# A change to a kernel

A Trainium2 kernel in raw Bass. Each change is traced through the code before it is run; then its result is given, and at the end why.

## The inputs

From the reference program:

~~~python
D_MODEL = 1024
BATCH = 1
SEQ = 1024
DEPTH = 1
DN_HEAD_DIM = 64
DN_WIDTH = D_MODEL // 4
DN_HEADS = DN_WIDTH // DN_HEAD_DIM
DN_CONV = 4
DN_CHUNK = 64
AT_HEAD_DIM = 64
AT_WIDTH = D_MODEL // 2
AT_HEADS = AT_WIDTH // AT_HEAD_DIM
WINDOWS = ((128, 1), (512, 4), (2048, 16))
AT_BLOCK = 128
N_BUCKETS = 32
MAX_DISTANCE = 2048
CV_WIDTH = D_MODEL // 4
CV_KERNEL = 31
MIX_WIDTH = DN_WIDTH + AT_WIDTH + CV_WIDTH
N_IN = 4 * DN_WIDTH + 2 * DN_HEADS + 3 * AT_WIDTH + 2 * CV_WIDTH
N_GROUPS = 4
EXPERTS_PER_GROUP = 8
N_EXPERTS = N_GROUPS * EXPERTS_PER_GROUP
TOP_K = 2
D_EXPERT = D_MODEL // 2
MOE_BLOCK = 128
NEG_INF = -1e30
EPS = 1e-6
kernel_name = 'hymba_style_deltanet_dilated_conformer_hmoe'
_drawn_inputs = setup_inputs
def setup_inputs(seed: int = 0) -> dict:
    key = jax.random.key(seed)
    ks = jax.random.split(key, 24)
    L = DEPTH
    def nrm(k, shape, scale):
        return jax.random.normal(k, shape, jnp.float32) * scale
    dt = jnp.exp(jax.random.uniform(ks[5], (L, DN_HEADS), minval=math.log(1e-3), maxval=math.log(1e-1)))
    return {
        'x': nrm(ks[0], (BATCH, SEQ, D_MODEL), 1.0),
        'norm_mix': 1.0 + nrm(ks[1], (L, D_MODEL), 0.02),
        'w_in': nrm(ks[2], (L, D_MODEL, N_IN), D_MODEL ** -0.5),
        'dn_conv': nrm(ks[3], (L, DN_CONV, 3 * DN_WIDTH), DN_CONV ** -0.5),
        'dn_a_log': jnp.log(jax.random.uniform(ks[4], (L, DN_HEADS), minval=1.0, maxval=16.0)),
        'dn_dt_bias': dt + jnp.log(-jnp.expm1(-dt)),
        'dn_out_norm': 1.0 + nrm(ks[6], (L, DN_HEAD_DIM), 0.02),
        'at_q_norm': 1.0 + nrm(ks[7], (L, AT_HEAD_DIM), 0.02),
        'at_k_norm': 1.0 + nrm(ks[8], (L, AT_HEAD_DIM), 0.02),
        'rel_bias': nrm(ks[9], (N_BUCKETS, AT_HEADS), 0.5),
        'cv_dw': nrm(ks[10], (L, CV_KERNEL, CV_WIDTH), CV_KERNEL ** -0.5),
        'cv_dw_bias': nrm(ks[11], (L, CV_WIDTH), 0.02),
        'cv_ln_g': 1.0 + nrm(ks[12], (L, CV_WIDTH), 0.02),
        'cv_ln_b': nrm(ks[13], (L, CV_WIDTH), 0.02),
        'w_out': nrm(ks[14], (L, MIX_WIDTH, D_MODEL), MIX_WIDTH ** -0.5),
        'norm_ffn': 1.0 + nrm(ks[15], (L, D_MODEL), 0.02),
        'router_group_w': nrm(ks[16], (L, D_MODEL, N_GROUPS), D_MODEL ** -0.5),
        'router_group_b': nrm(ks[17], (L, N_GROUPS), 0.01),
        'router_expert_w': nrm(ks[18], (L, D_MODEL, N_EXPERTS), D_MODEL ** -0.5),
        'router_expert_b': nrm(ks[19], (L, N_EXPERTS), 0.01),
        'ex_gate': nrm(ks[20], (L, N_EXPERTS, D_MODEL, D_EXPERT), D_MODEL ** -0.5),
        'ex_up': nrm(ks[21], (L, N_EXPERTS, D_MODEL, D_EXPERT), D_MODEL ** -0.5),
        'ex_down': nrm(ks[22], (L, N_EXPERTS, D_EXPERT, D_MODEL), D_EXPERT ** -0.5),
    }
def setup_inputs(seed=0):
    import zlib
    import numpy as np
    out = dict(_drawn_inputs(seed))
    spreads = {}
    factors = {'dn_out_norm': 12.251,
     'at_q_norm': 8.0,
     'at_k_norm': 6.009,
     'cv_ln_g': 11.572,
     'cv_ln_b': 4.465,
     'router_group_b': 17.519,
     'router_expert_b': 12.344,
     'norm_ffn': 3.178}
    for name, (base, spread) in spreads.items():
        noise = np.random.default_rng([zlib.crc32(name.encode()), seed]).standard_normal(out[name].shape)
        drawn = base * np.exp(spread * noise) if base else spread * noise
        out[name] = jnp.asarray(drawn.astype(out[name].dtype))
    for name, factor in factors.items():
        out[name] = (out[name] * factor).astype(out[name].dtype)
    return out
~~~

## The kernel

This version passes the check below. Parts that the changes do not touch are left out, as marked.

~~~python
import math
from contextlib import ExitStack
import numpy as np
import concourse.bass as bass
from concourse import mybir
F32 = mybir.dt.float32
U32 = mybir.dt.uint32
ALU = mybir.AluOpType
ACT = mybir.ActivationFunctionType
AX = mybir.AxisListType
P = 128
SEQ = 1024
D = 1024
TILES = SEQ // P
# ... lines 15 to 17 left out
DN_HEADS, HD = 4, 64
DN_W = DN_HEADS * HD
DN_TAPS = 4
AT_HEADS = 8
AT_W = AT_HEADS * HD
# ... lines 23 to 26 left out
N_BUCKETS, MAX_DISTANCE = 32, 2048
# ... lines 28 to 31 left out
NREL = SEQ + P
LEVELS = 7
C_ID, C_TRI, C_ONE, C_NEG, C_LVL = 0, P, 2 * P, 3 * P, 4 * P
# ... lines 35 to 43 left out
NCONST = C_EJ + 256
# ... lines 45 to 52 left out
P_LNB = P_LNG + 2
# ... lines 54 to 60 left out
NPARAM = P_RBIAS + GROUPS + EXPERTS
# ... lines 62 to 77 left out
def distance_constants():
# ... lines 79 to 85 left out
    rows = np.zeros((N_BUCKETS + 1, NREL), np.float32)
    rows[bucket, np.arange(NREL)] = 1.0
    rows[N_BUCKETS] = np.where(reach > 0, np.log(np.maximum(reach, 1)), NEG)
    return rows
# ... lines 90 to 99 left out
STEPS = projection_steps()
# ... lines 101 to 103 left out
WGROUPS = [(O_CU, 512), (0, 512), (512, 520), (1032, 512), (1544, 512), (2056, 512)]
GW = 520
DN_PIECES = (["split", "ss", "qkn", "norm", "gram", "inv1"]
# ... lines 107 to 127 stand in the diff
    for phase in range(beside_v, phases):
        i, k = divmod(phase, DN_LAG)
        at = (phase - beside_v) / (phases - beside_v)
        if i:
            pieces.append((("dn", i - 1, k + DN_LAG), at))
        if i < TILES:
            pieces.append((("dn", i, k), at + 0.5 / (phases - beside_v)))
    out = []
    for t in range(TILES):
        out.append(("v", t))
        out += [("dn", 0, k) for k in range(t * beside_v // TILES, (t + 1) * beside_v // TILES)]
    total, done = sum(c for _, c in attention), 0
    for event, cost in attention:
        while pieces and pieces[0][1] * total <= done:
            out.append(pieces.pop(0)[0])
# ... lines 143 to 150 stand in the diff
    with ctx:
        def sem(name):
            return ctx.enter_context(nc.semaphore(name))
        arena = ctx.enter_context(nc.sbuf_tensor("arena", [P, 53200], F32))
        ps = ctx.enter_context(nc.psum_tensor("ps", [P, 8, 512], F32))
        def cut(at, *dims):
            size = int(np.prod(dims))
            flat = arena[:, at:at + size]
            if len(dims) == 1:
                return flat
            names = "abcd"[:len(dims)]
            return flat.rearrange("p (%s) -> p %s" % (" ".join(names), " ".join(names)),
                                  **{n: d for n, d in zip(names[1:], dims[1:])})
        A, B, C, DV, E, F, G, H, I, J = 0, 8192, 16512, 24704, 28800, 34964, 41108, 43220, 45328, 47376
        hT = cut(A, KC, SEQ)
        wb = cut(B, 2, KC, GW)
        x_all = cut(C, TILES, D)
        qkT = cut(C, 2, 4, SEQ)
        v_tok = cut(DV, TILES, AT_W)
        dpad = cut(E, 6, SEQ + 3)
        dconv = cut(F, 6, SEQ)
        zg = cut(G, TILES, DN_W)
        ab = cut(G + 2048, TILES, 8)
        ypad = cut(H, 2, SEQ + 30)
        yc = cut(I, 2, SEQ)
        mixT_cv = yc
        cst = cut(J, NCONST)
        par = cut(J + NCONST, NPARAM)
        K = J + NCONST + NPARAM
        gate32 = cut(K, 9, 32)
        K += 9 * 32
        small = cut(K, 64)
        K += 64
        junk = cut(K, D)
        stage = cut(K + D, 2, AT_W)
        sqb = cut(K + 2 * D, AT_W)
        assert K + 2 * D + AT_W <= 53200
# ... lines 188 to 197 stand in the diff
        At = cut(E + 2048, 4, P)
        qkD = [cut(at, 4, P) for at in (E + 2560, A + 4864)]
        AM = cut(E + 3072, 2, 4, P)
        T = cut(E + 4096, 4, P)
        Tt = [cut(at, 4, P) for at in (E + 4608, A + 5376)]
        Xs = cut(E + 5120, 4, P)
# ... lines 204 to 224 stand in the diff
        padded = cut(r0, TILES, 8)
        gtop = cut(r0 + 64, TILES, 8)
        gtop_i = cut(r0 + 128, TILES, 8).bitcast(U32)
# ... lines 228 to 242 left out
        before = cut(r0 + 1664, TILES, EXPERTS)
# ... lines 244 to 250 left out
        r1 = A + 6144
# ... lines 252 to 266 left out
        tok_t = cut(r1 + 1000, 2)
        dst_i = cut(r1 + 860, 2).bitcast(U32)
        W = [cut(E, 3 * KC * DE), cut(C, 3 * KC * DE)]
# ... lines 270 to 276 stand in the diff
        actT = cut(A + 1024, FC, P)
        ys = cut(K, 2, D)
        fx = cut(B, TILES, D)
        fy = [cut(at, TILES, D) for at in (C, C + 8192)]
        x2_dram = nc.dram_tensor("x2_rows", [SEQ, D], F32).ap()
        h2_dram = nc.dram_tensor("h2_rows", [SEQ, D], F32).ap()
        y_dram = nc.dram_tensor("expert_rows", [2 * SEQ, D], F32).ap()
        ident = cst[:, C_ID:C_ID + P]
# ... lines 285 to 291 left out
        g_col, beta, t1, t2, t3, Gc, Gtot, eG, ekd = (gate32[:, n, :] for n in range(9))
        ss = small[:, 0:8]
        rs = small[:, 8:16]
# ... lines 295 to 302 stand in the diff
        dss = small[:, 40:48]
        drs = small[:, 56:64]
        egl_all = t3
        negG = t2
        def bc_h(col, n=HD):
            return col.unsqueeze(2).to_broadcast([P, col.shape[1], n])
        def bc_f(mat, n):
            return mat.unsqueeze(1).to_broadcast([P, n, mat.shape[1]])
        def flipped(ap):
            dims = [list(d) for d in ap.ap]
            step, n = dims[-1]
            dims[-1] = [-step, n]
            return bass.AP(tensor=ap.tensor, offset=ap.offset + step * (n - 1), ap=dims)
        bias_dram = nc.dram_tensor("bias_by_distance", [AT_HEADS, NREL], F32).ap()
# ... lines 317 to 330 left out
        slab_in = [sem(f"slab_in{n}") for n in range(2)]
        pads_zero = sem("pads_zero")
        proj_done = sem("proj_done")
# ... lines 334 to 356 left out
        s_scores = sem("s_scores")
        s_max = sem("s_max")
        s_exp = sem("s_exp")
        s_turn = sem("s_turn")
# ... lines 361 to 369 stand in the diff
        d_pool = sem("d_pool")
        w_out_in = sem("w_out_in")
        ffn_in = sem("ffn_in")
# ... lines 373 to 455 left out
        def pe_at(i, mark):
            return PE_ORDER.index((i, mark)) + 1
        def act_at(i, mark):
            return ACT_ORDER.index((i, mark)) + 1
        def dve_at(i, mark):
            return DVE_ORDER.index((i, mark)) + 1
        def pool_at(i, mark):
            return POOL_ORDER.index((i, mark)) + 1
        TURNS = []
# ... lines 465 to 473 stand in the diff
        first_turn = {}
        last_turn = {}
# ... lines 476 to 481 stand in the diff
        @block.sync
        def _(sp):
            sp.dma_start(cst, a["constants"]).then_inc(consts_in, 16)
            for t in range(TILES):
                sp.dma_start(x_all[:, t, :], a["x"][t * P:(t + 1) * P, :]).then_inc(x_in[t], 16)
            for g, (c0, width) in enumerate(WGROUPS):
                if g >= 2:
                    sp.wait_ge(proj_done, group_end[g - 2])
                sp.dma_start(wb[:, g % 2, :, 0:width],
                             a["w_in"][:, c0:c0 + width].rearrange("(k p) n -> p k n", p=P)).then_inc(w_in_sem[g % 2], 16)
                if g == 0:
                    sp.dma_start(tabE[0:N_BUCKETS + 1, :], a["distances"]).then_inc(onehot_in, 16)
            sp.wait_ge(proj_done, len(STEPS))
# ... lines 495 to 508 stand in the diff
            sp.dma_start(router, a["router"].rearrange("(k p) n -> p k n", p=P)).then_inc(ffn_in, 16)
            for t in range(2):
                sp.dma_start(xs[:, t, :], a["x"][t * P:(t + 1) * P, :]).then_inc(xs_in[t], 16)
# ... lines 512 to 524 left out
            for t in range(TILES):
# ... lines 526 to 528 left out
                sp.dma_start(h2_dram[t * P:(t + 1) * P, :], h2s[:, t % 2, :]).then_inc(h2_out[t % 2], 16)
# ... lines 530 to 563 left out
            for t in range(TILES):
                for c in range(2):
                    sp.dma_start(fy[c][:, t, :], y_dram[c * SEQ + t * P:c * SEQ + (t + 1) * P, :]).then_inc(final_in[t], 16)
# ... lines 567 to 571 left out
        def _(pe):
            mm, tr = nc.tensor.matmul, nc.tensor.transpose
# ... lines 574 to 597 left out
            def project(n):
# ... lines 599 to 619 left out
                last.then_inc(proj_done, 1)
            for n in range(FIRST_V):
# ... lines 622 to 638 left out
                if n == FIRST_QK + 7:
# ... lines 640 to 642 left out
                    mm(ps[:, 6, 32:64], ones, g_col, start=True, stop=True).then_inc(cv_mean, 1)
            D0, D1, D2, PV, TB = 0, 1, 2, 3, 4
            def dn(i, k):
# ... lines 646 to 675 left out
                elif piece == "gram":
                    pe.wait_ge(d_act, act_at(i, "norm"))
                    for h in range(4):
                        rows = slice(HD * (h % 2), HD * (h % 2) + HD)
# ... lines 680 to 743 left out
                elif piece == "emit":
# ... lines 745 to 748 left out
                    for h in range(4):
                        mm(ps[:, D1, h * HD:(h + 1) * HD], qkD[i % 2][:, h, :], vn[:, h * HD:(h + 1) * HD], start=True, stop=True)
                    for pair in range(2):
                        cols = slice(pair * P, (pair + 1) * P)
                        last = mm(ps[:, D0, pair * P:(pair + 1) * P], kd[i % 2][:, cols], vn[:, cols], start=True, stop=True)
                    last.then_inc(d_pe, 1)
                elif piece == "out":
# ... lines 756 to 758 left out
                    for pair in range(2):
                        last = tr(ps[:, D2, pair * P:(pair + 1) * P], o1[:, pair * P:(pair + 1) * P], ident)
                    last.then_inc(d_pe, 1)
            idx = 0
            for ev in SCHEDULE:
                if ev[0] == "v":
                    project(FIRST_V + ev[1])
# ... lines 766 to 812 stand in the diff
            pe.wait_ge(d_act, len(ACT_ORDER))
            pe.wait_ge(cv_out, 2)
            def out_rows(t):
                if t >= 2:
# ... lines 817 to 823 stand in the diff
                pe.wait_ge(h2_done, t + 1)
                if t:
                    pe.wait_ge(h2T_done, t)
                for k in range(KC):
                    last = tr(ps[:, 4 + k // 4, (k % 4) * P:(k % 4 + 1) * P], h2s[:, t % 2, k * P:(k + 1) * P], ident)
                last.then_inc(h2_turned, 1)
            def logits_of(t):
# ... lines 831 to 837 left out
                for k in range(KC):
                    last = mm(ps[:, 6, 0:36], h2T[:, t % 2, k, :], router[:, k, :], start=(k == 0), stop=(k == KC - 1))
                last.then_inc(logit_mm, 1)
            def ranks_of(t):
# ... lines 842 to 845 left out
                mm(ps[:, 6, 64:96], tri, hots[:, t, :], start=True, stop=False)
                last = mm(ps[:, 6, 64:96], ones, before[:, t, :], start=False, stop=True)
                if t == TILES - 1:
                    mm(ps[:, 6, 96:128], ones, hots[:, t, :], start=True, stop=False)
                    last = mm(ps[:, 6, 96:128], ones, before[:, t, :], start=False, stop=True)
                last.then_inc(rank_mm, 1)
            def list_of(t):
                for m in (2 * t, 2 * t + 1):
# ... lines 854 to 860 stand in the diff
                        stage_of(t - behind)
            def turn_rows(slot, u, pair):
                pe.wait_ge(rows_in[u], 16 * (pair + 1))
                at_least(pe, rowsT_a, slot)
                at_least(pe, rowsT_v, slot)
                for k in range(KC):
                    last = tr(ps[:, k // 4, (k % 4) * P:(k % 4 + 1) * P], hg[:, u, k * P:(k + 1) * P], ident)
                last.then_inc(rows_turned, 1)
            def gate_up(slot, u, pair):
# ... lines 870 to 873 left out
                for k in range(KC):
                    mm(ps[:, 2, :], hgT[:, u, k, :], w_gate[u][:, k, :], start=(k == 0), stop=(k == KC - 1))
                for k in range(KC):
                    last = mm(ps[:, 3, :], hgT[:, u, k, :], w_up[u][:, k, :], start=(k == 0), stop=(k == KC - 1))
                last.then_inc(gu_mm, 1)
            def turn_act(slot):
                pe.wait_ge(act_done, slot + 1)
                at_least(pe, actT_done, slot)
                for k in range(FC):
                    last = tr(ps[:, 4, k * P:(k + 1) * P], act_g[:, k * P:(k + 1) * P], ident)
# ... lines 884 to 906 left out
        def _(v):
            tt, ts, stt = nc.vector.tensor_tensor, nc.vector.tensor_scalar, nc.vector.scalar_tensor_tensor
            nc.vector.memset(ypad[:, :, 0:30], 0.0)
            nc.vector.memset(dpad[:, :, 0:3], 0.0).then_inc(pads_zero, 1)
            def take_hT(t):
                for half in range(2):
                    v.wait_ge(hT_turned, 2 * t + half + 1)
                    k0 = 4 * half
                    tt(hT[:, k0:k0 + 4, t * P:(t + 1) * P], ps[:, 2 * (t % 2) + half, :].rearrange("p (k n) -> p k n", k=4),
                       bc_h(par[:, P_GMIX + k0:P_GMIX + k0 + 4], P), ALU.mult).then_inc(hT_done, 1)
# ... lines 917 to 920 left out
            for n, (g, kind, c, m) in enumerate(STEPS):
                if kind == "glu":
                    v.wait_ge(proj_done, n + 1)
# ... lines 924 to 958 left out
            nc.vector.reciprocal(junk, junk).then_inc(cv_varsb, 1)
# ... lines 960 to 964 left out
            tt(zg.rearrange("p t (h d) -> p (t h) d", d=HD), zg.rearrange("p t (h d) -> p (t h) d", d=HD),
               bc_f(par[:, P_ON:P_ON + HD], TILES * DN_HEADS), ALU.mult).then_inc(zg_done, 1)
# ... lines 967 to 975 left out
            for j in range(16):
# ... lines 977 to 995 left out
                if j < 8:
                    ts(ss2[:, j % 2, :], ss2[:, j % 2, :], HD * EPS, None, ALU.add).then_inc(qk_ss, 1)
                else:
                    ts(ss2[:, j % 2, :], ss2[:, j % 2, :], 1.0 / HD, EPS, ALU.mult, ALU.add).then_inc(qk_ss, 1)
                v.wait_ge(qk_rs, j + 1)
                s3 = stage[:, j % 2, :].rearrange("p (h d) -> p h d", d=HD)
                tt(s3, s3, bc_h(rs2[:, j % 2, :]), ALU.mult).then_inc(qk_normed, 1)
# ... lines 1003 to 1008 left out
            def dn(i, k):
# ... lines 1010 to 1020 left out
                elif piece == "qkn":
                    v.wait_ge(d_pool, pool_at(i, "rs"))
                    t8 = tok[:, 0:512].rearrange("p (h d) -> p h d", d=HD)
                    tt(t8, t8, bc_h(drs), ALU.mult).then_inc(d_dve, 1)
# ... lines 1025 to 1049 left out
                elif piece == "carry":
# ... lines 1051 to 1056 left out
                    tt(R, vb[i % 2], tmp, ALU.subtract).then_inc(d_dve, 1)
# ... lines 1058 to 1067 left out
                elif piece == "osum":
                    v.wait_ge(d_pool, pool_at(i, "osq"))
                    nc.vector.tensor_reduce(dss[:, 0:4], dsq[:, 0:256].rearrange("p (h d) -> p h d", d=HD), AX.X, ALU.add)
                    nc.vector.drain()
                    ts(dss[:, 0:4], dss[:, 0:4], 1.0 / HD, EPS, ALU.mult, ALU.add).then_inc(d_dve, 1)
                    tt(o1, o1, zg[:, i, :], ALU.mult)
                elif piece == "onorm":
                    nc.vector.drain()
                    v.wait_ge(d_pool, pool_at(i, "ors"))
                    o3 = o1.rearrange("p (h d) -> p h d", d=HD)
                    tt(o3, o3, bc_h(drs[:, 0:4]), ALU.mult).then_inc(d_dve, 1)
            v.wait_ge(qk_turned, 16)
# ... lines 1080 to 1130 stand in the diff
                v.wait_ge(out_mm, t + 1)
                v.wait_ge(xs_in[t % 2], 16 * (t // 2 + 1))
                tt(xs[:, t % 2, :], ps[:, 2 * (t % 2):2 * (t % 2) + 2, :].rearrange("p b n -> p (b n)"), xs[:, t % 2, :],
                   ALU.add).then_inc(x2_done, 1)
            def gained(t):
# ... lines 1136 to 1139 left out
                stt(h2s[:, t % 2, :], xs[:, t % 2, :], rs[:, t:t + 1], g_ffn, ALU.mult, ALU.mult).then_inc(h2_done, 1)
# ... lines 1141 to 1205 left out
            for t in range(TILES + 3):
# ... lines 1207 to 1209 left out
                if t == TILES - 1:
                    nc.vector.memset(hg, 0.0).then_inc(hg_zero, 1)
# ... lines 1212 to 1291 left out
        def _(act):
            f = nc.scalar.activation
            act.dma_start(par, a["params"]).then_inc(params_in, 16)
            def scaled(t):
                act.wait_ge(rms_done, t + 1)
                f(x_all[:, t, :], x_all[:, t, :], ACT.Copy, scale=rs[:, t:t + 1]).then_inc(h_scaled, 1)
            for t in range(TILES):
                act.wait_ge(x_in[t], 16)
                act.wait_ge(sumsq_done, t)
                f(junk, x_all[:, t, :], ACT.Square, accum_out=ss[:, t:t + 1]).then_inc(sumsq_done, 1)
# ... lines 1302 to 1306 left out
            f(bvec[0:AT_HEADS, :].rearrange("p (c n) -> p c n", c=3), ps[0:AT_HEADS, 5:8, 0:384], ACT.Copy).then_inc(table_sb, 1)
            act.wait_ge(table_sb, 1)
            act.dma_start(bias_dram, bvec[0:AT_HEADS, :]).then_inc(bias_out, 16)
            def put_qk(j):
# ... lines 1311 to 1313 left out
                f(qkT[:, j // 8, :, (j % 8) * P:(j % 8 + 1) * P], flipped(turned) if j < TILES else turned,
                  ACT.Copy, scale=par[:, col:col + 1]).then_inc(qk_out, 1)
            def take_v(t):
                act.wait_ge(proj_done, FIRST_V + t + 1)
                f(v_tok[:, t, :], ps[:, (6, 7, 3)[t % 3], :], ACT.Copy).then_inc(act_took, 1)
            act.wait_ge(pads_zero, 1)
            for n, (g, kind, c, m) in enumerate(STEPS[:FIRST_V]):
                if kind == "glu":
                    continue
                act.wait_ge(proj_done, n + 1)
# ... lines 1324 to 1339 left out
                if n == 20:
                    act.wait_ge(cv_centred, 1)
                    for c2 in range(2):
                        f(ypad[:, c2, 0:SEQ], yc[:, c2, :], ACT.Square).then_inc(cv_squared, 1)
# ... lines 1344 to 1346 left out
                if n == FIRST_QK + 2:
# ... lines 1348 to 1350 left out
                    f(ea, par[:, P_ALOG:P_ALOG + 4], ACT.Exp).then_inc(gate_a, 1)
                    act.wait_ge(gate_a, 1)
                    f(t2, t2, ACT.Ln, bias=1.0).then_inc(gate_a, 1)
                if n == FIRST_QK + 13:
                    act.wait_ge(gate_v, 5)
                    f(eG, Gc, ACT.Exp).then_inc(gate_a, 1)
                    f(ekd, ekd, ACT.Exp).then_inc(gate_a, 1)
                    f(egl_all, Gtot, ACT.Exp).then_inc(gate_a, 1)
# ... lines 1359 to 1362 left out
                if n == FIRST_QK + 11:
                    act.wait_ge(cv_normed, 1)
                    for c2 in range(2):
                        f(yc[:, c2, :], yc[:, c2, :], ACT.Silu, scale=par[:, P_LNG + c2:P_LNG + c2 + 1],
                          bias=par[:, P_LNB + c2:P_LNB + c2 + 1]).then_inc(cv_out, 1)
            def dn(i, k):
# ... lines 1369 to 1371 left out
                if piece == "split":
# ... lines 1373 to 1376 left out
                    f(tok[:, 0:512], ps[:, 0, :], ACT.Copy)
                    f(tok[:, 512:768], ps[:, 1, 0:256], ACT.Copy).then_inc(d_act, 1)
# ... lines 1379 to 1381 left out
                    for h in range(4):
                        last = f(dI[:, h, :], ps[:, 2, h * P:(h + 1) * P], ACT.Exp, bias=negG[:, 4 * i + h:4 * i + h + 1])
                    last.then_inc(d_act, 1)
                elif piece == "norm":
# ... lines 1386 to 1390 left out
                    f(tT[i % 2].rearrange("p c m n -> p c (m n)"), ps[:, 0:2, 0:384], ACT.Copy).then_inc(d_act, 1)
                elif piece[0] == "x":
                    act.wait_ge(d_pe, pe_at(i, piece))
                    f(Xs.rearrange("p h n -> p (h n)"), ps[:, 2, :], ACT.Copy).then_inc(d_act, 1)
                elif piece == "fresh":
                    act.wait_ge(d_pe, pe_at(i, "fresh"))
# ... lines 1397 to 1403 stand in the diff
                if ev[0] == "v":
                    take_v(ev[1])
# ... lines 1406 to 1436 stand in the diff
            def rows2(t):
                act.wait_ge(h2_turned, t + 1)
                if t >= 2:
                    act.wait_ge(logit_mm, t - 1)
                f(h2T[:, t % 2].rearrange("p k n -> p (k n)"), ps[:, 4:6, :].rearrange("p b n -> p (b n)"), ACT.Copy)\
                    .then_inc(h2T_done, 1)
            for t in range(TILES):
                act.wait_ge(x2_done, t + 1)
                act.wait_ge(x2_sq, t)
                f(junk3, xs[:, t % 2, :], ACT.Square, accum_out=ss[:, t:t + 1]).then_inc(x2_sq, 1)
# ... lines 1447 to 1450 left out
            f(gexp, gexp, ACT.Exp)
            f(e_diff, e_diff, ACT.Exp).then_inc(route_a, 1)
            def rowsT(slot, u):
                act.wait_ge(rows_turned, slot + 1)
                at_least(act, gu_mm, slot - 1)
                f(hgT[:, u, 0:4, :], ps[:, 0, :].rearrange("p (k n) -> p k n", k=4), ACT.Copy).then_inc(rowsT_a, 1)
# ... lines 1457 to 1460 left out
            def put_act(slot):
                act.wait_ge(act_turned, slot + 1)
                at_least(act, down_mm, slot)
                f(actT.rearrange("p k n -> p (k n)"), ps[:, 4, :], ACT.Copy).then_inc(actT_done, 1)
            def result(slot, u, pair):
                act.wait_ge(down_mm, slot + 1)
                at_least(act, y_out[u], pair * 16)
                f(ys[:, u, 0:512], ps[:, 5, :], ACT.Copy).then_inc(y_a, 1)
# ... lines 1469 to 1480 left out
        def _(pool):
            tt, ts = nc.gpsimd.tensor_tensor, nc.gpsimd.tensor_scalar
            pool.wait_ge(consts_in, 16)
            for t in range(TILES):
                pool.wait_ge(sumsq_done, t + 1)
                ts(ss[:, t:t + 1], ss[:, t:t + 1], 1.0 / D, EPS, ALU.mult, ALU.add).then_inc(meansq_done, 1)
# ... lines 1487 to 1499 left out
            def dn(i, k):
# ... lines 1501 to 1520 left out
                elif piece == "qkn":
# ... lines 1522 to 1526 left out
                    tt(h4(kb), h4(tok[:, 256:512]), bc_h(beta[:, ti]), ALU.mult).then_inc(d_pool, 1)
# ... lines 1528 to 1552 left out
            for t in range(TILES):
                pool.wait_ge(x2_sq, t + 1)
                ts(ss[:, t:t + 1], ss[:, t:t + 1], 1.0 / D, EPS, ALU.mult, ALU.add).then_inc(x2_ms, 1)
                pool.wait_ge(x2_ms, t + 1)
                tt(rs[:, t:t + 1], ss[:, t:t + 1], half_neg[:, 0:1], ALU.pow).then_inc(x2_rs, 1)
            def gather(slot, u, pair):
# ... lines 1559 to 1562 left out
                nc.gpsimd.indirect_dma_start(hg[:, u, :], None, h2_dram, bass.IndirectOffsetOnAxis(ap=tok_b[:, u:u + 1], axis=0),
                                             bounds_check=SEQ - 1, oob_is_err=False).then_inc(rows_in[u], 16)
            def scatter(slot, u, pair):
# ... lines 1566 to 1572 left out
                nc.gpsimd.indirect_dma_start(y_dram, bass.IndirectOffsetOnAxis(ap=dst_i[:, u:u + 1], axis=0), ys[:, u, :], None,
                                             bounds_check=2 * SEQ - 1, oob_is_err=False).then_inc(y_out[u], 16)
# ... lines 1575 to 1624 left out
~~~

## The check

Each version is built for the chip and then run in the instruction-level simulator with its race detector on. The run must end, and the outputs must be finite and agree with the reference within bounds. A version can fail by a data race, a semaphore race, a deadlock, NaN or inf, wrong values, a read of memory that it has not written, or a refusal by the build. The simulator fills memory that was never written with NaN and refuses most reads of bytes that still belong to an earlier tile.

## Change 1, to the kernel above

~~~diff
--- before.py
+++ after.py
@@ -107,21 +107,29 @@
              + [f"{s}{lv}" for lv in range(1, LEVELS) for s in ("x", "y")]
              + ["carry", "fresh", "emit", "osum", "onorm", "out"])
 DN_LAG = len(DN_PIECES) // 2
-def attention_step(n):
-    pair, rest = divmod(n, 2 * TILES)
-    return pair, rest // 2, rest % 2
+STEP_PAIRS = AT_HEADS // 2
+N_STEPS = STEP_PAIRS * TILES
+def attention_step(m):
+    return divmod(m, TILES)
+def score_chunks(m):
+    wide = (attention_step(m)[1] + 1) * P
+    return [(c0, min(512, wide - c0)) for c0 in range(0, wide, 512)]
+CHUNKS = [(m, c) for m in range(N_STEPS) for c in range(len(score_chunks(m)))]
+CHUNKS_PER_PAIR = len(CHUNKS) // STEP_PAIRS
 def mixer_schedule():
-    n_att = TILES * AT_HEADS
     attention = []
-    for n in range(n_att + 8):
-        if n < n_att:
-            attention.append((("scores", n), 1.5 * attention_step(n)[1] + 2))
-        if 1 <= n <= n_att:
-            attention.append((("turn", n - 1), 1.5 * attention_step(n - 1)[1] + 2))
-        if 2 <= n <= n_att + 1:
-            attention.append((("values", n - 2), 0.5 * attention_step(n - 2)[1] + 1))
-        if n % 8 == 4 and n >= 12:
-            attention.append((("att_out", n // 8 - 1), 1))
+    for m in range(N_STEPS + 2):
+        if m < N_STEPS:
+            for c, (_, w) in enumerate(score_chunks(m)):
+                attention.append((("scores", m, c), w / P + 1))
+        if m >= 2:
+            attention.append((("values", m - 2), attention_step(m - 2)[1] + 1.5))
+            if (m - 2) % 4 == 3:
+                attention.append((("att", (m - 2) // 4), 0.5))
+        if 1 <= m <= N_STEPS:
+            attention.append((("turn", m - 1), attention_step(m - 1)[1] + 1.5))
+            if (m - 1) % 4 == 3:
+                attention.append((("zt", (m - 1) // 4), 0.5))
     pieces = []
     phases = (TILES + 1) * DN_LAG
     beside_v = DN_LAG
@@ -143,8 +151,8 @@
         out.append(event)
         done += cost
     return out + [p for p, _ in pieces]
-def turn_groups(n):
-    blocks = attention_step(n)[1] + 1
+def turn_groups(m):
+    blocks = 2 * (attention_step(m)[1] + 1)
     return [(g, min(4, blocks - g)) for g in range(0, blocks, 4)]
 def build(nc, a, out, debug_stop=None):
     ctx = ExitStack()
@@ -188,10 +196,11 @@
         tabE = cut(F, 1152)
         bvec = cut(F + 1152, 1152)
         slab = cut(A, 2, 2, SEQ)
-        prob = cut(B, 2, SEQ)
-        probT = cut(B + 2048, 2, SEQ)
+        prob = cut(B, 2, 2, SEQ)
+        probT = cut(A + 6144, 2 * SEQ)
         mixT_at = cut(B + 4096, 4, SEQ)
-        mixT_dn = cut(H, 2, SEQ)
+        mxs = cut(H + 1536, 16)
+        mixT_dn = cut(G, TILES, 2, P)
         tok = cut(E, 3 * DN_W)
         tT = [cut(at, 2, 3, P) for at in (E + 768, A + 4096)]
         dI = cut(E + 1536, 4, P)
@@ -204,21 +213,22 @@
         Tg = cut(K, 4, P)
         dsq = cut(K + 512, 512)
         kb = cut(K + 1024, DN_W)
-        kd = [cut(at, DN_W) for at in (K + 1280, A + 5888)]
-        vb = [cut(at, DN_W) for at in (K + 1536, A + 6144)]
+        kd = [cut(at, DN_W) for at in (K + 1280, H + 1024)]
+        vb = [cut(at, DN_W) for at in (K + 1536, H + 1280)]
         R = cut(K + 1792, DN_W)
         vn = cut(K + 2048, DN_W)
         o1 = cut(K + 2304, DN_W)
         tmp = cut(K + 2560, DN_W)
         Sst = cut(K + 2816, 2, P)
-        att = cut(E + 5632, AT_W)
+        rzx = cut(H, AT_W)
+        rzb = cut(H + 512, AT_W)
         assert K + 3072 <= 53200
         w_out = [cut(at, D) for at in (C, C + SEQ, C + 2 * SEQ, C + 4 * SEQ, C + 5 * SEQ, C + 6 * SEQ, A, A + D)]
         xs = cut(B, 2, D)
         g_ffn = cut(B + 2048, D)
         router = cut(B + 3072, KC, 36)
         logits = cut(B + 3360, TILES, 36)
-        h2s = cut(G, 2, D)
+        h2s = cut(H, 2, D)
         h2T = cut(K, 2, KC, P)
         junk3 = cut(K + 2048, D)
         r0 = A + 2048
@@ -270,7 +280,7 @@
         w_gate = [w[:, 0:KC * DE].rearrange("p (k n) -> p k n", k=KC) for w in W]
         w_up = [w[:, KC * DE:2 * KC * DE].rearrange("p (k n) -> p k n", k=KC) for w in W]
         w_down = [w[:, 2 * KC * DE:].rearrange("p (k n) -> p k n", k=FC) for w in W]
-        hg = cut(H, 2, D)
+        hg = cut(G, 2, D)
         hgT = cut(I, 2, KC, P)
         silu_g = cut(A, DE)
         act_g = cut(A + 512, DE)
@@ -295,8 +305,8 @@
         ss2 = small[:, 16:32].rearrange("p (u h) -> p u h", u=2)
         rs2 = small[:, 32:48].rearrange("p (u h) -> p u h", u=2)
         ea = small[:, 48:52]
-        mx = small[:, 52:54]
-        nmx = small[:, 54:56]
+        mx = mxs[:, 0:8].rearrange("p (u c h) -> p u c h", u=2, c=2)
+        nmx = mxs[:, 8:12].rearrange("p (u h) -> p u h", u=2)
         Z = small[:, 16:32].rearrange("p (u h) -> p u h", u=2)
         rZ = small[:, 32:40]
         egl = small[:, 0:16].rearrange("p (t c) -> p t c", c=2)
@@ -361,9 +371,8 @@
         s_turned_a = sem("s_turned_a")
         s_turned_v = sem("s_turned_v")
         s_values = sem("s_values")
+        s_rz = sem("s_rz")
         s_att = sem("s_att")
-        s_attT = sem("s_attT")
-        s_attT_out = sem("s_attT_out")
         d_pe = sem("d_pe")
         d_act = sem("d_act")
         d_dve = sem("d_dve")
@@ -465,9 +474,9 @@
         for ev in SCHEDULE:
             if ev[0] == "turn":
                 TURNS += [("p", ev[1], g, c) for g, c in turn_groups(ev[1])]
-            elif ev[0] == "att_out":
-                TURNS.append(("o", ev[1], 0, 4))
-        TAKER = ["v" if (n % 2) else "a" for n in range(len(TURNS))]
+            elif ev[0] == "zt":
+                TURNS.append(("z", ev[1], 0, 4))
+        TAKER = ["v" if (n % 2 and TURNS[n][0] == "p") else "a" for n in range(len(TURNS))]
         def taken(idx):
             who = TAKER[idx]
             return (s_turned_a if who == "a" else s_turned_v), TAKER[:idx + 1].count(who)
@@ -476,6 +485,8 @@
         for n, (kind, m, g, c) in enumerate(TURNS):
             first_turn.setdefault((kind, m), n)
             last_turn[(kind, m)] = n
+        def chunks_before(m, c=0):
+            return CHUNKS.index((m, c))
         def att_place(group):
             return mixT_at[:, group // 2, group % 2 * 512:(group % 2 + 1) * 512].rearrange("p (c n) -> p c n", c=4)
         block = ctx.enter_context(nc.Block())
@@ -495,14 +506,13 @@
             sp.wait_ge(bias_out, 16)
             for pair in range(AT_HEADS // 2):
                 if pair >= 2:
-                    sp.wait_ge(s_max, 2 * TILES * (pair - 1))
+                    sp.wait_ge(s_max, CHUNKS_PER_PAIR * (pair - 1))
                 src = bass.AP(tensor=bias_dram.tensor, offset=2 * pair * NREL, ap=[[1, P], [NREL, 2], [1, SEQ]])
                 sp.dma_start(slab[:, pair % 2], src).then_inc(slab_in[pair % 2], 16)
-            n_att = TILES * AT_HEADS
-            sp.wait_ge(s_max, 3 * 2 * TILES)
+            sp.wait_ge(s_max, 3 * CHUNKS_PER_PAIR)
             for k in range(KC):
                 sp.dma_start(w_out[k], a["w_out"][k * P:(k + 1) * P, :]).then_inc(w_out_in, 16)
-            sp.wait_ge(s_values, n_att)
+            sp.wait_ge(s_values, N_STEPS)
             sp.wait_ge(s_turned_a, TAKER.count("a"))
             sp.wait_ge(s_turned_v, TAKER.count("v"))
             sp.dma_start(g_ffn, a["norm_ffn"]).then_inc(ffn_in, 16)
@@ -766,47 +776,52 @@
                     if ev[1] == 0:
                         turn_qk(15)
                 elif ev[0] == "scores":
-                    n = ev[1]
-                    pair, i, hh = attention_step(n)
-                    if n == 0:
+                    m, c = ev[1], ev[2]
+                    pair, i = attention_step(m)
+                    if m == 0:
                         pe.wait_ge(qk_out, 16)
                         pe.wait_ge(act_took, len(STEPS) - 4)
-                    rows = slice(HD * hh, HD * hh + HD)
-                    pe.wait_ge(s_max, n)
-                    for c0 in range(0, (i + 1) * P, 512):
-                        w = min(512, (i + 1) * P - c0)
-                        last = mm(ps[:, 6 + c0 // 512, 0:w], qkT[rows, 0, pair, i * P:(i + 1) * P],
+                    pe.wait_ge(s_max, chunks_before(m, c))
+                    c0, w = score_chunks(m)[c]
+                    for hh in range(2):
+                        rows = slice(HD * hh, HD * hh + HD)
+                        last = mm(ps[:, 6 + hh, 0:w], qkT[rows, 0, pair, i * P:(i + 1) * P],
                                   qkT[rows, 1, pair, c0:c0 + w], start=True, stop=True)
                     last.then_inc(s_scores, 1)
                 elif ev[0] == "dn":
                     dn(ev[1], ev[2])
                 elif ev[0] == "turn":
-                    n = ev[1]
-                    pe.wait_ge(s_exp, n + 1)
-                    for g, cnt in turn_groups(n):
+                    m = ev[1]
+                    wide = attention_step(m)[1] + 1
+                    pe.wait_ge(s_exp, m + 1)
+                    for g, cnt in turn_groups(m):
                         if idx >= 2:
                             pe.wait_ge(*taken(idx - 2))
                         for c in range(cnt):
-                            last = tr(ps[:, TB + idx % 2, c * P:(c + 1) * P], prob[:, n % 2, (g + c) * P:(g + c + 1) * P], ident)
+                            hh, b = divmod(g + c, wide)
+                            last = tr(ps[:, TB + idx % 2, c * P:(c + 1) * P], prob[:, m % 2, hh, b * P:(b + 1) * P], ident)
                         last.then_inc(s_turn, 1)
                         idx += 1
                 elif ev[0] == "values":
-                    n = ev[1]
-                    pair, i, hh = attention_step(n)
-                    if n % 8 == 0 and n:
-                        pe.wait_ge(s_att, n // 8)
-                    for who in range(first_turn[("p", n)], last_turn[("p", n)] + 1):
+                    m = ev[1]
+                    pair, i = attention_step(m)
+                    if m % 4 == 0 and m:
+                        pe.wait_ge(s_att, m // 4)
+                    for who in range(first_turn[("p", m)], last_turn[("p", m)] + 1):
                         pe.wait_ge(*taken(who))
                     for b in range(i + 1):
-                        last = mm(ps[:, PV, n % 8 * HD:(n % 8 + 1) * HD], probT[:, n % 2, b * P:(b + 1) * P],
-                                  v_tok[:, b, pair * P + hh * HD:pair * P + (hh + 1) * HD], start=(b == 0), stop=(b == i))
+                        for hh in range(2):
+                            j = hh * (i + 1) + b
+                            last = mm(ps[HD * hh:HD * hh + HD, PV, i % 4 * P:(i % 4 + 1) * P],
+                                      v_tok[:, b, pair * P + hh * HD:pair * P + (hh + 1) * HD],
+                                      probT[:, j * P:(j + 1) * P], start=(b == 0), stop=(b == i))
                     last.then_inc(s_values, 1)
-                elif ev[0] == "att_out":
-                    i = ev[1]
-                    pe.wait_ge(s_att, i + 1)
+                elif ev[0] == "zt":
+                    g = ev[1]
+                    pe.wait_ge(s_rz, g + 1)
                     pe.wait_ge(*taken(idx - 2))
                     for c in range(4):
-                        last = tr(ps[:, TB + idx % 2, c * P:(c + 1) * P], att[:, c * P:(c + 1) * P], ident)
+                        last = tr(ps[:, TB + idx % 2, c * P:(c + 1) * P], rzx[:, c * P:(c + 1) * P], ident)
                     last.then_inc(s_turn, 1)
                     idx += 1
             pe.wait_ge(w_out_in, 16 * KC)
@@ -817,7 +832,7 @@
                     pe.wait_ge(x2_done, t - 1)
                 for half in range(2):
                     for k in range(KC):
-                        last = mm(ps[:, 2 * (t % 2) + half, :], mixT[k][:, t * P:(t + 1) * P],
+                        last = mm(ps[:, 2 * (t % 2) + half, :], mixT(k, t),
                                   w_out[k][:, half * 512:(half + 1) * 512], start=(k == 0), stop=(k == KC - 1))
                 last.then_inc(out_mm, 1)
             def turn_h2(t):
@@ -854,7 +869,10 @@
                     pe.wait_ge(list_v, m + 1)
                     mm(ps[:, 7, 0:256], r_hot[:, m % 2, :], r_val[:, m % 2, :], start=(m == 0), stop=(m == 2 * TILES - 1))\
                         .then_inc(list_mm, 1)
-            mixT = [mixT_dn[:, 0], mixT_dn[:, 1]] + [mixT_at[:, c] for c in range(4)] + [mixT_cv[:, 0], mixT_cv[:, 1]]
+            def mixT(k, t):
+                if k < 2:
+                    return mixT_dn[:, t, k, :]
+                return (mixT_at[:, k - 2] if k < 6 else mixT_cv[:, k - 6])[:, t * P:(t + 1) * P]
             for t in range(TILES + 4):
                 for stage_of, behind in ((out_rows, 0), (logits_of, 2), (list_of, 4), (ranks_of, 3), (turn_h2, 1)):
                     if 0 <= t - behind < TILES:
@@ -1080,51 +1098,55 @@
             idx = 0
             for ev in SCHEDULE:
                 if ev[0] == "scores":
-                    n = ev[1]
-                    pair, i, hh = attention_step(n)
-                    L = (i + 1) * P
-                    v.wait_ge(slab_in[pair % 2], 16 * (pair // 2 + 1))
-                    if n == 0:
-                        v.wait_ge(proj_done, len(STEPS))
-                    v.wait_ge(s_scores, n + 1)
-                    if n >= 2:
-                        v.wait_ge(s_turn, first_turn[("p", n - 1)])
-                        v.wait_ge(s_exp, n - 1)
-                    scores = ps[:, 6:8, :].rearrange("p b n -> p (b n)")[:, 0:L]
-                    nc.vector.tensor_tensor_reduce(prob[:, n % 2, 0:L], scores, slab[:, pair % 2, hh, 896 - i * P:896 - i * P + L],
-                                                   1.0, -3e38, ALU.add, ALU.max, mx[:, n % 2:n % 2 + 1])
-                    nc.vector.drain()
-                    ts(nmx[:, n % 2:n % 2 + 1], mx[:, n % 2:n % 2 + 1], -1.0, None, ALU.mult).then_inc(s_max, 1)
+                    m, c = ev[1], ev[2]
+                    pair, i = attention_step(m)
+                    if c == 0:
+                        v.wait_ge(slab_in[pair % 2], 16 * (pair // 2 + 1))
+                        if m == 0:
+                            v.wait_ge(proj_done, len(STEPS))
+                        if m >= 2:
+                            v.wait_ge(s_turn, last_turn[("p", m - 2)] + 1)
+                    v.wait_ge(s_scores, chunks_before(m, c) + 1)
+                    c0, w = score_chunks(m)[c]
+                    for hh in range(2):
+                        nc.vector.tensor_tensor_reduce(prob[:, m % 2, hh, c0:c0 + w], ps[:, 6 + hh, 0:w],
+                                                       slab[:, pair % 2, hh, 896 - i * P + c0:896 - i * P + c0 + w],
+                                                       1.0, -3e38, ALU.add, ALU.max, mx[:, m % 2, c, hh:hh + 1])
+                    if c + 1 < len(score_chunks(m)):
+                        nc.vector.drain().then_inc(s_max, 1)
+                    else:
+                        nc.vector.drain()
+                        if c:
+                            tt(mx[:, m % 2, 0, :], mx[:, m % 2, 0, :], mx[:, m % 2, 1, :], ALU.max)
+                            nc.vector.drain()
+                        ts(nmx[:, m % 2, :], mx[:, m % 2, 0, :], -1.0, None, ALU.mult).then_inc(s_max, 1)
                 elif ev[0] == "dn":
                     dn(ev[1], ev[2])
                 elif ev[0] == "turn":
-                    n = ev[1]
-                    for g, cnt in turn_groups(n):
+                    m = ev[1]
+                    for g, cnt in turn_groups(m):
                         if TAKER[idx] == "v":
                             v.wait_ge(s_turn, idx + 1)
-                            if n >= 2:
-                                v.wait_ge(s_values, n - 1)
-                            nc.vector.tensor_copy(probT[:, n % 2, g * P:(g + cnt) * P], ps[:, 4 + idx % 2, 0:cnt * P])\
+                            if m:
+                                v.wait_ge(s_values, m)
+                            nc.vector.tensor_copy(probT[:, g * P:(g + cnt) * P], ps[:, 4 + idx % 2, 0:cnt * P])\
                                 .then_inc(s_turned_v, 1)
                         idx += 1
-                elif ev[0] == "values":
-                    n = ev[1]
-                    if n % 8 == 7:
-                        v.wait_ge(s_values, n + 1)
-                        v.wait_ge(s_exp, n + 1)
-                        if n > 8:
-                            v.wait_ge(s_turn, first_turn[("o", n // 8 - 1)] + 1)
-                        nc.vector.reciprocal(rZ, Z[:, n // 8 % 2, :])
-                        nc.vector.drain()
-                        tt(att.rearrange("p (h d) -> p h d", d=HD), ps[:, 3, :].rearrange("p (h d) -> p h d", d=HD),
-                           bc_h(rZ), ALU.mult).then_inc(s_att, 1)
-                elif ev[0] == "att_out":
-                    i = ev[1]
-                    if TAKER[idx] == "v":
-                        v.wait_ge(s_turn, idx + 1)
-                        nc.vector.tensor_copy(att_place(i), flipped(ps[:, 4 + idx % 2, :].rearrange("p (c n) -> p c n", c=4)))\
-                            .then_inc(s_turned_v, 1)
+                elif ev[0] == "zt":
+                    g = ev[1]
+                    v.wait_ge(s_exp, 4 * g + 4)
+                    if g:
+                        v.wait_ge(s_turn, first_turn[("z", g - 1)] + 1)
+                    nc.vector.reciprocal(rZ, Z[:, g % 2, :])
+                    nc.vector.drain()
+                    nc.vector.tensor_copy(rzx.rearrange("p (h d) -> p h d", d=HD), bc_h(rZ)).then_inc(s_rz, 1)
                     idx += 1
+                elif ev[0] == "att":
+                    g = ev[1]
+                    v.wait_ge(s_values, 4 * g + 4)
+                    v.wait_ge(*taken(first_turn[("z", g)]))
+                    tt(att_place(g), flipped(ps[:, 3, :].rearrange("p (c n) -> p c n", c=4)),
+                       flipped(rzb.rearrange("p (c n) -> p c n", c=4)), ALU.mult).then_inc(s_att, 1)
             v.wait_ge(ffn_in, 32)
             v.wait_ge(params_in, 16)
             def residual(t):
@@ -1397,7 +1419,7 @@
                     f(vn, ps[:, 0, 0:256], ACT.Copy).then_inc(d_act, 1)
                 elif piece == "out":
                     act.wait_ge(d_pe, pe_at(i, "out"))
-                    f(mixT_dn[:, :, i * P:(i + 1) * P], ps[:, 2, 0:256].rearrange("p (c n) -> p c n", c=2),
+                    f(mixT_dn[:, i], ps[:, 2, 0:256].rearrange("p (c n) -> p c n", c=2),
                       ACT.Copy).then_inc(d_act, 1)
             idx = 0
             for ev in SCHEDULE:
@@ -1406,31 +1428,35 @@
                     if ev[1] == 0:
                         put_qk(15)
                 elif ev[0] == "scores":
-                    n = ev[1]
-                    L = (attention_step(n)[1] + 1) * P
-                    act.wait_ge(s_max, n + 1)
-                    if n % 8 == 0 and n >= 16:
-                        act.wait_ge(s_att, n // 8 - 1)
-                    f(prob[:, n % 2, 0:L], prob[:, n % 2, 0:L], ACT.Exp, bias=nmx[:, n % 2:n % 2 + 1],
-                      accum_out=Z[:, n // 8 % 2, n % 8:n % 8 + 1]).then_inc(s_exp, 1)
+                    m, c = ev[1], ev[2]
+                    if c + 1 < len(score_chunks(m)):
+                        continue
+                    L = (attention_step(m)[1] + 1) * P
+                    act.wait_ge(s_max, chunks_before(m, c) + 1)
+                    if m % 4 == 0 and m >= 8:
+                        act.wait_ge(s_rz, m // 4 - 1)
+                    for hh in range(2):
+                        last = f(prob[:, m % 2, hh, 0:L], prob[:, m % 2, hh, 0:L], ACT.Exp, bias=nmx[:, m % 2, hh:hh + 1],
+                                 accum_out=Z[:, m // 4 % 2, m % 4 * 2 + hh:m % 4 * 2 + hh + 1])
+                    last.then_inc(s_exp, 1)
                 elif ev[0] == "dn":
                     dn(ev[1], ev[2])
                 elif ev[0] == "turn":
-                    n = ev[1]
-                    for g, cnt in turn_groups(n):
+                    m = ev[1]
+                    for g, cnt in turn_groups(m):
                         if TAKER[idx] == "a":
                             act.wait_ge(s_turn, idx + 1)
-                            if n >= 2:
-                                act.wait_ge(s_values, n - 1)
-                            f(probT[:, n % 2, g * P:(g + cnt) * P], ps[:, 4 + idx % 2, 0:cnt * P], ACT.Copy)\
+                            if m:
+                                act.wait_ge(s_values, m)
+                            f(probT[:, g * P:(g + cnt) * P], ps[:, 4 + idx % 2, 0:cnt * P], ACT.Copy)\
                                 .then_inc(s_turned_a, 1)
                         idx += 1
-                elif ev[0] == "att_out":
-                    i = ev[1]
-                    if TAKER[idx] == "a":
-                        act.wait_ge(s_turn, idx + 1)
-                        f(att_place(i), flipped(ps[:, 4 + idx % 2, :].rearrange("p (c n) -> p c n", c=4)),
-                          ACT.Copy).then_inc(s_turned_a, 1)
+                elif ev[0] == "zt":
+                    g = ev[1]
+                    act.wait_ge(s_turn, idx + 1)
+                    if g:
+                        act.wait_ge(s_att, g)
+                    f(rzb, ps[:, 4 + idx % 2, :], ACT.Copy).then_inc(s_turned_a, 1)
                     idx += 1
             act.wait_ge(d_pe, len(PE_ORDER))
             act.wait_ge(d_dve, len(DVE_ORDER))
~~~

### Trace

1. Hunks in order.
- Schedule: a step is now `(pair, i)`, 32 in all. Score events are per chunk, and `att` and `zt` replace `att_out`. `turn_groups` covers both heads.
- Buffers: `prob` B..B+4096, one `probT` A+6144..A+8192, `mxs` H+1536, `mixT_dn` at G, second `kd`/`vb` at H+1024/H+1280, `rzx`/`rzb` at H and H+512, `h2s` to H, `hg` to G, `mx`/`nmx` into `mxs`.
- Semaphores: `s_rz` is new; `s_attT` and `s_attT_out` are gone. `TAKER` gives every "z" turn to ACT.
- SP: waits are rescaled to chunks.
- PE: scores go to banks 6+hh, values to bank 3 as [64 channels, queries], and `zt` transposes `rzx`. The `wait_ge(s_att, i + 1)` of `att_out` goes. `mixT(k, t)` replaces the list.
- DVE: chunked reduce, `zt` reciprocal and spread, `att` multiply. ACT: exp for two heads, `rzb` copy, new `mixT_dn` layout.

2. Chunk counts. Tiles i=0..3 have one chunk and i=4..7 have two, so a pair has 12 and the total is 48. `s_max` rises once per chunk, on the drain for a non-last chunk and on `ts` for the last. For m=0, PE waits 0 and DVE waits `s_scores` 1. For m=4, c=1, the index is 5, so PE waits 5 and DVE waits 6. SP waits 12 before slab pair 2 and 36 before `w_out`. At 36, pairs 0..2 are finished, and the `w_out` slots C+0,1,2,4,5,6 times SEQ and A..A+2048 avoid pair 3's q/k and slab[1]. Slab slice at i=7, c0=512 is 512..1024, in bounds.

3. Is `prob` overwritten early? DVE at m waits `last_turn[("p", m-2)] + 1` of `s_turn`. PE raised that after `s_exp` m-1, so ACT's exp and its read of `nmx[m%2]` are behind it too. Each idx increments `s_turn` once, "z" turns included, so the numbers agree. Between the reduces and `tt`/`ts` stand drains, which covers the same-engine read-after-write of `mx`.

4. Single `probT`: both copiers wait `s_values` m, meaning values(m-1) is complete. Iteration k orders values(k-2) before turn(k-1), so PE reaches it first. Index j = hh*(i+1)+b matches `divmod(g + c, wide)`. At i=7 there are 16 blocks, 2048 words, the exact size.

5. Values orientation: lhsT is `v_tok` [128, 64], rhs is `probT` [128, 128], out is partitions 64*hh..+64 in columns i%4*128 of bank 3. Could interleaved starts of the two heads destroy sums? Per the Trainium skill on PSUM, `first_mm` clears bits per bank and written quadrant; head 0 holds quadrants 0,1 and head 1 holds 2,3, so no. Later columns' starts clear only bits of finished groups. Score matmuls from row tiles 0 and 64 go to different banks, 6 and 7.

6. Normaliser values: Z column is m%4*2+hh. `rzx` spreads it over 64 columns each, so transposed block c holds 1/Z on partitions hh*64+d, columns the reversed queries. Both inputs of `att` are flipped alike, one from PSUM and one from SBUF. `att_place(g)` is pair g//2, half g%2, which matches m//4. The values agree with the old layout.

7. Reuse of `rzx`, `rzb`, Z. DVE `zt` g waits the PE read of g-1; ACT waits `s_att` g before rewriting `rzb`; ACT at m=8 waits `s_rz` 1 before Z[0]. Each awaited event stands earlier in SCHEDULE: zt g in iteration 4g+4, att g in 4g+5, values(4g+4) in 4g+6. No cycle is found.

8. Region moves. `mixT_dn[:, i]` occupies the same 256 words as `zg[:, i, :]`; the osum multiply by `zg` is issued before onorm, whose increment PE's transpose depends on, and ACT waits that. H held `ypad`, whose use ends in the projection phase before tile 1's `kd`/`vb`; the exact Pool waits are left out. `h2s` at H ends at H+2048, before I. `hg` at G ends before `ab` and still sits on `mixT_dn`, the same relation the two had at H; DVE lines around the memset are partly left out.

9. Consumers of the last `att`. Group 6 and below: PE values(28) executes `wait_ge(s_att, 7)`. Group 7 has no values(32), so PE never waits `s_att` 8. Is `mixT_at` read too early? Tile 4 is the first to need group 7; `out_rows(4)` waits `x2_done` 3, incremented by DVE after att 7 in its strict FIFO. That read is ordered.

10. Does bank 3 get the same protection? att 7 reads `ps[:, 3, :]`. After the schedule PE runs `wait_ge(w_out_in, 16 * KC)`, `wait_ge(d_act, len(ACT_ORDER))`, `wait_ge(cv_out, 2)`, then `out_rows(0)` into banks 0,1, and `out_rows(1)` into `ps[:, 2 * (t % 2) + half, :]`, banks 2 and 3. The `if t >= 2` excludes any `x2_done` wait at t=1. In the stage loop at t=1, `out_rows` comes first, before `turn_h2(0)`, so `h2_done` does not help.

11. Could `d_act` carry the order indirectly? Costs per pair are 48+40+40+1+1 = 130, total 520. With 24 pieces DN_LAG is 12, and the last piece, `out` of tile 7, has at = 95/96, about 514.6. Before values(31) `done` is 511; before att 7 it is 519.5. So every dn piece is emitted ahead of att 7, and DVE does nothing signalled between att 7 and `residual(0)`. `d_act` therefore says nothing of att 7. `w_out_in` depends on `s_max` 36, far earlier, and `cv_out` belongs to the projections.

12. The removed `att_out` had PE wait `s_att` 8 before its last transposes, which is what held bank 3 back. Now att 7 (DVE read of bank 3, all quadrants) and `out_rows(1)` half 1 (PE write of the same bank) have no path between them. The sixteen matmuls of `out_rows(0)` make time, but time is no ordering; the Trainium skill asks for PSUM to be guarded by bank and quadrant with a semaphore.

13. Weighing: arithmetic, counts and layouts close. The remaining doubts (Pool waits on H, an increment on a drain) are slight. The unordered pair on bank 3 exists in every schedule, and a detector working from semaphore order should report it as a data race at the start of the output projection.

Verdict before the run: it fails with a data race (chance of passing: 9 in 100).

### Result

The version failed with a data race.

~~~text
PsumBankConflict: PSUM bank conflict (core 0): PE WRITE(ps) and the earlier DVE READ(ps) both use PSUM bank 3, partitions 0-31, and nothing orders them: the earlier instruction is DVE instruction #731 and engine PE is only synchronized with DVE instructions through #730.
Prior Instruction I-5528 : DVE TensorTensor wait:S[s_turned_a]>=48 out=[dt.float32@arena_set+15872:[[53200, 128], [1, 512]]] in=[dt.float32@ps_set+1663:[[4096, 128], [128, 4], [-1, 128]], dt.float32@arena_set+43859:[[53200, 128], [128, 4], [-1, 128]]] op=AluOpType.mult  update:S[s_att]++1
Current Instruction I-3349 :  PE Matmult out=[dt.float32@ps_set+1536:[[4096, 128], [1, 512]]] in=[dt.float32@arena_set+17024:[[53200, 128], [1, 512]], dt.float32@arena_set+41364:[[53200, 128], [1, 128]]] start_tensor_calc=True stop_tensor_calc=False tile_size=(128, 128) tile_position=(0, 0) 
~~~

## Trying a fix

Steps 10 to 12 found it: DVE #731 is att 7, reading bank 3 (`ps_set+1663`) and writing `arena_set+15872`; the PE write at `ps_set+1536` is `out_rows(1)`, half 1. PE needs `s_att` 8 before the output projection, which the removed `att_out` wait supplied.

~~~diff
--- before.py
+++ after.py
@@ -828,4 +828,5 @@
             pe.wait_ge(d_act, len(ACT_ORDER))
             pe.wait_ge(cv_out, 2)
+            pe.wait_ge(s_att, N_STEPS // 4)
             def out_rows(t):
                 if t >= 2:
~~~

`N_STEPS // 4` is 8, and DVE raises `s_att` once for each of groups 0 to 7, so the count is reachable. Att 7 needs only values(31) and the last "z" copy, both issued before this wait, so no deadlock arises. Bank 3 and group 7 of `mixT_at` are then ordered for every `out_rows`. The risk left is a second fault later, chiefly in the moved `h2s` and `hg` or in the enlarged use of A by `probT`, where several users are left out. Chance of passing: 87 in 100.

The patched version passed the check.

The run confirms that the wait for 8 closes the race and that no second fault follows in the simulator; the patched version was not run on a chip. The patch cures the fault. It gives up the overlap of `out_rows(0)`, banks 0 and 1, with the last `att`; a wait inside `out_rows` at t = 1 would keep it. "both issued before this wait" is inexact: the last "z" copy is ACT's, and what PE issued is the transposes it needs.

## Why change 1 failed

The rule comes from the message and from the Trainium skill on PSUM: a PE write and a VectorE access to one bank and quadrant need a semaphore between them. In the passing kernel PE's final `att_out` waited `s_att` 8, so everything after it, the output projection included, was ordered. The change kept PE waits on `s_att` only at values steps, the last for 7 at m = 28. The chip does not arbitrate; overlap raises `PSUM_COLLISION` and can corrupt the read. Nothing prevents the overlap on a chip; whether the two accesses do meet there was not tried.

The trace in hindsight. The forecast before the first run was right. Steps 10 to 12 decided it, and they hold. The schedule sums of step 11 hold on a recount as well, and the message bears out that `d_act` carries no order over the last `att`. Step 8 rested on left-out Pool and DVE lines for the reuse of H and for `hg`. The pass of the patched version settles those doubts, and the one about an increment on a drain, for the simulator only.

To carry over. When a restructured loop drops a PE wait on an evacuation semaphore, check that the last increment is still ordered before the next phase's first write to that PSUM bank, by a wait on PE for it or for a later signal that is ordered after that evacuation. Waits placed only at the next group's start leave the final group uncovered.
